# Two-layer transformer with differential attention, then grouped-query attention, and feed-forward blocks

A Trainium2 kernel in raw Bass, and a series of changes to it. Each change is traced through the code, then its result is given.

Each phase opens its SBUF buffers and semaphores through `scope` and runs one `nc.Block`, in which every engine has its own program and is ordered against the others only by semaphore counts. The sync queue loads most weights and most tables (gpsimd loads `b.sin` in `phase_diff_attention` and `phase_gqa_attention`), the scalar engine copies weights and evacuates PSUM, and gpsimd subtracts to form the low halves of the weights. In `phase_diff_attention` and `phase_gqa_attention` the tensor engine puts scores into PSUM banks from 0 up and sends its other products through a `Ring` that alternates between banks 6 and 7 under `full` and `free` counts. These two phases make eight passes, one per head or, in grouped-query attention, per pair of heads, each in ten steps over nine query tiles of 128, with a softmax that subtracts the maximum. Head outputs go to `g.o_save` in DRAM, and the output projection reads them back from there.

## The inputs

The reference program's inputs, by name, type and shape:

~~~text
x_prompt: float32 [1, 128, 1024]
x_sample: float32 [1, 1024, 1024]
cache_k_diff: float32 [1, 1, 8, 128, 128]
cache_v_diff: float32 [1, 1, 8, 128, 128]
cache_k_gqa: float32 [1, 1, 4, 128, 64]
cache_v_gqa: float32 [1, 1, 4, 128, 64]
c: float32 [1, 1024]
c_ctx: float32 [1024]
mod_w: float32 [2, 1024, 6144]
mod_b: float32 [2, 6144]
norm_attn: float32 [2, 1024]
norm_ffn: float32 [2, 1024]
w_qkv_diff: float32 [1, 1024, 3072]
w_o_diff: float32 [1, 1024, 1024]
lambda_diff: float32 [1, 4, 64]
subln_diff: float32 [1, 128]
w_qkv_gqa: float32 [1, 1024, 1536]
w_o_gqa: float32 [1, 1024, 1024]
q_norm_gqa: float32 [1, 64]
k_norm_gqa: float32 [1, 64]
w_up: float32 [2, 1024, 5632]
conv_w: float32 [2, 3, 5632]
conv_b: float32 [2, 5632]
w_down: float32 [2, 2816, 1024]
final_norm: float32 [1024]
~~~

## The kernel

This version passes the check below. Parts that the changes do not touch are left out, as marked.

~~~python
from collections import namedtuple
from contextlib import ExitStack
import numpy as np
import concourse.bass as bass
from concourse import mybir
F32 = mybir.dt.float32
F32R = mybir.dt.float32r
ALU = mybir.AluOpType
ACT = mybir.ActivationFunctionType
AX = mybir.AxisListType
P = 128
D = 1024
KC = D // P
NS = 1024
NP = 128
T = NS + NP
TT = T // P
NB = 384
NN = T // NB
PAST = 128
EPS = 1e-6
GRID_W = 64
HEADS = 8
DH = 64
SCALE = DH ** -0.5
KW = PAST + NS + NP
QT = NS // P
NKEY = PAST + NS
D_FF = 2816
FC = D_FF // P
GROUPS = FC // 2
PADT = NS + 1 + NP
WORK = 6
LAMBDA_INIT = 0.2
SH_A, SC_A, G_A, SH_F, SC_F, G_F = (KC * i for i in range(6))
NMOD = 6 * KC
# ... lines 37 to 45 left out
class Ring:
    def __init__(self, before, per_head, names, head):
        self.names = {n: i for i, n in enumerate(names)}
        assert len(self.names) == len(names)
# ... lines 50 to 65 left out
    def wait_earlier_read(self, eng, free):
        for n in (self.before - 2, self.before - 1):
            eng.wait_ge(free[WORK + n % 2], self.index * (self.per_head // 2) + n // 2 + 1)
def wait_both(eng, first, second):
    values = [w[1] if isinstance(w[1], int) else eng.to_reg(w[1]) for w in (first, second)]
    for (sem, _), value in zip((first, second), values):
        eng.wait_ge(sem, value)
class Chain:
    def __init__(self, eng, sem, value=0):
        self.eng, self.sem, self.value = eng, sem, value
    def __call__(self, ins):
        ins.then_inc(self.sem, 1)
        self.value = self.value + 1
        self.eng.wait_ge(self.sem, self.value)
def chunks(ap):
    return ap.rearrange("(k p) n -> p k n", p=P)
class Shared:
    pass
def build(nc, a):
    ctx = ExitStack()
    g = Shared()
    g.nc, g.a, g.stack, g.norm_sems, g.out_sems, g.ffn_sems = nc, a, ctx, {}, {}, {}
    with ctx:
        sb = lambda n, s, d=F32: ctx.enter_context(nc.sbuf_tensor(n, s, d))
        g.PS = ctx.enter_context(nc.psum_tensor("psum", [P, 8, 512], F32))
        g.ident = sb("ident", [P, P])
        g.ones_d = sb("ones_d", [P, 1])
        g.ones_v = sb("ones_v", [P, 1])
# ... lines 94 to 101 left out
        g.x_save = nc.dram_tensor("x_save", [P, KC, T], F32, kind="Internal").ap()
        g.o_save = nc.dram_tensor("o_save", [HEADS, P, T], F32, kind="Internal").ap()
        g.k_save = nc.dram_tensor("k_save", [2, P, 2, KW], F32, kind="Internal").ap()
        g.v_save = nc.dram_tensor("v_save", [2, P, (KW // P) * P], F32, kind="Internal").ap()
        with ExitStack() as s:
            g.x = s.enter_context(nc.sbuf_tensor("x_a", [P, KC, T], F32))
            phase_input(g)
            phase_norm(g, 0)
        for layer in range(2):
            with ExitStack() as s:
                (phase_diff_attention, phase_gqa_attention)[layer](g)
            with ExitStack() as s:
                g.x = s.enter_context(nc.sbuf_tensor(f"x_{layer}", [P, KC, T], F32))
# ... lines 115 to 121 left out
PC_C, PC_CTX, PC_NA, PC_NF, PC_FIN, PC_SUB, PC_QN, PC_KN = 0, 8, 16, 32, 48, 56, 57, 58
PC_MB = P
PC_CW = 2 * P
PC_CB = PC_CW + 2 * 3 * 2 * FC
def scope(g, name, sbufs, sems, shared=None):
    s = ExitStack()
    held = {n: s.enter_context(g.nc.sbuf_tensor(f"{name}_{n}", shape, dt)) for n, (shape, dt) in sbufs.items()}
    for n in sems.split():
        if shared is None:
            held[n] = s.enter_context(g.nc.semaphore(f"{name}_{n}"))
        else:
            if n not in shared:
                shared[n] = g.stack.enter_context(g.nc.semaphore(n))
            held[n] = shared[n]
    return namedtuple("Phase", held)(**held), s
def phase_input(g):
    nc, a, PS = g.nc, g.a, g.PS
    b, stack = scope(g, "in", {
        "rows": ([P, 5, P], F32), "xn": ([P, 3, D], F32), "sc": ([P, KC, 32], F32),
        "mw": ([P, 4, 2048], F32), "mrow": ([P, 2, 512], F32), "lrow": ([P, 4, DH], F32),
        "lprod": ([P, 2, DH], F32), "lsum": ([P, 2], F32), "lexp": ([P, 2], F32)},
# ... lines 143 to 146 left out
    with stack, nc.Block() as block:
        @block.sync
        def _(sp):
            sp.wait_ge(b.zeroed, 1)
            R = b.rows
# ... lines 152 to 300 left out
        def _(act):
            for k in range(KC):
                if k >= 2:
                    act.wait_ge(b.acc_d, a0 + max(1, k - 2))
                act.activation(b.sq[:, k % 2, :], g.x[:, k, :], ACT.Square).then_inc(b.sq_d, 1)
            for k in range(KC):
                act.wait_ge(b.xr_d, k0 + k + 1)
                for lo, hi, cond in segments:
                    last = act.activation(g.Hh[:, k, lo:hi], b.xr[:, k % 2, lo:hi], ACT.Identity,
                                          bias=g.mod[:, shift + k, cond:cond + 1], scale=g.coef[:, which, k, cond:cond + 1])
                last.then_inc(b.hi_d, 1)
# ... lines 312 to 336 left out
        def _(pool):
            pool.wait_ge(b.ms_d, which + 1)
            pool.tensor_tensor(b.r[:, :], b.ms[:, :], g.half[:, 0:TT], ALU.pow).then_inc(b.r_d, 1)
            for k in range(KC):
                pool.wait_ge(b.full_d, k0 + k + 1)
                pool.wait_ge(b.hi_d, k0 + k + 1)
                pool.tensor_tensor(g.Hl[:, k, :], b.full[:, k % 2, :], g.Hh[:, k, :].bitcast(F32), ALU.subtract)\
                    .then_inc(b.lo_d, 1)
        @block.tensor
        def _(pe):
            pe.wait_ge(b.acc_d, a0 + KC - 1)
            for t in range(TT):
                last = pe.matmul(PS[:, 0, t:t + 1], b.acc[:, t * P:(t + 1) * P], g.ones_d[:, :], start=True, stop=True)
            last.then_inc(b.stat, 1)
            pe.wait_ge(b.r_d, which + 1)
            for t in range(TT):
                last = pe.matmul(PS[:, 1 + t // 3, (t % 3) * P:(t % 3 + 1) * P], b.r[:, t:t + 1].to_broadcast([P, P]),
                                 g.ident[:, :], start=True, stop=True)
            last.then_inc(b.bc, 1)
        @block.sync
        def _(sp):
            if not ffn:
                sp.dma_start(g.x_save, g.x[:, :, :]).then_inc(b.saved, 16)
                sp.wait_ge(b.saved, 16 * (layer + 1))
# ... lines 361 to 380 left out
        def _(sp):
            for k in range(HEADS):
                if k >= 2:
                    sp.wait_ge(b.o_lo, k0 + k - 1)
                sp.dma_start(b.o[:, k % 2, :], g.o_save[k]).then_inc(o_in[k % 2], 16)
            sp.dma_start(g.x[:, :, :], g.x_save).then_inc(b.x_in, 16)
# ... lines 387 to 397 left out
            def w_hi(m):
                act.wait_ge(w_in[m % 2], i0 + (16 if layer == 0 else 64) * (m // 2 + 1))
                if m >= 2:
                    act.wait_ge(b.mm, b0 + 3 * (m - 1))
                act.activation(b.wh[:, m % 2, :, :], b.wr[:, m % 2, :, :], ACT.Copy).then_inc(b.w_hi, 1)
# ... lines 403 to 414 left out
        def _(pool):
            for m in range(KC):
                pool.wait_ge(b.w_hi, k0 + m + 1)
                pool.tensor_tensor(b.wl[:, m % 2, :, :], b.wr[:, m % 2, :, :], b.wh[:, m % 2, :, :].bitcast(F32),
                                   ALU.subtract).then_inc(b.w_lo, 1)
        @block.tensor
        def _(pe):
            pe.wait_ge(b.o_lo, k0 + HEADS)
            for m in range(KC):
                pe.wait_ge(b.w_lo, k0 + m + 1)
                for n in range(NN):
                    if m >= 2:
                        pe.wait_ge(b.added, b0 + 3 * (m - 2) + n + 1)
                    linear_bank(g, pe, 3 * (m % 2) + n, b.wh[:, m % 2], b.wl[:, m % 2], n).then_inc(b.mm, 1)
        @block.vector
        def _(dve):
            for k in range(HEADS):
                dve.wait_ge(b.o_hi, k0 + k + 1)
                dve.tensor_tensor(g.Hl[:, k, :], b.o[:, k % 2, :], g.Hh[:, k, :].bitcast(F32), ALU.subtract)\
                    .then_inc(b.o_lo, 1)
            dve.wait_ge(b.x_in, 16 * (layer + 1))
            for m in range(KC):
                for n in range(NN):
                    dve.wait_ge(b.mm, b0 + 3 * m + n + 1)
                    add_gated(g, dve, m, n, 3 * (m % 2) + n, gate).then_inc(b.added, 1)
# ... lines 440 to 445 left out
def phase_ffn(g, layer):
# ... lines 447 to 456 left out
    DN = KC * NN
# ... lines 458 to 487 left out
            def w_hi(i, j, fresh=False):
                act.wait_ge(w_in[j % 2], 16 * (2 * i + j // 2 + 1))
                if not fresh:
                    act.wait_ge(b.up_mm, 4 * i + j - 1)
                act.activation(b.wh[:, j % 2, :, :], b.wr[:, j % 2, :, :], ACT.Copy).then_inc(b.w_hi, 1)
# ... lines 493 to 525 left out
            def w_lo(i, j):
                pool.wait_ge(b.w_hi, 4 * i + j + 1)
                pool.tensor_tensor(b.wl[:, j % 2, :, :], b.wr[:, j % 2, :, :], b.wh[:, j % 2, :, :].bitcast(F32),
                                   ALU.subtract).then_inc(b.w_lo, 1)
# ... lines 530 to 631 left out
        def _(pe):
            for t in range(TT):
                if t >= 4:
                    pe.wait_ge(b.y_d, t - 3)
                for k in range(KC):
                    last = pe.transpose(PS[:, 2 * (t % 4) + k // 4, (k % 4) * P:(k % 4 + 1) * P],
                                        g.x[:, k, t * P:(t + 1) * P], g.ident[:, :])
                last.then_inc(b.xt, 1)
# ... lines 640 to 642 left out
        def _(act):
            act.dma_start(b.w[:, :], a.final_norm.partition_broadcast(P)).then_inc(b.w_in, 16)
            for t in range(TT):
                act.wait_ge(b.xt, t + 1)
                if t:
                    act.wait_ge(b.sq_d, t)
                act.activation(two(b.sq[:, :]), tile(t), ACT.Square, accum_out=b.ss[:, t:t + 1]).then_inc(b.sq_d, 1)
        @block.gpsimd
        def _(pool):
            for t in range(TT):
                pool.wait_ge(b.ms_d, t + 1)
                pool.tensor_tensor(b.r[:, t:t + 1], b.ms[:, t:t + 1], g.half[:, 0:1], ALU.pow).then_inc(b.r_d, 1)
# ... lines 655 to 670 left out
        def _(sp):
            for t in range(TT):
                sp.wait_ge(b.y_d, t + 1)
                dst = a.y_sample[0, t * P:(t + 1) * P, :] if t < QT else a.y_prompt[0, :, :]
                sp.dma_start(dst, b.y[:, t % 2, :]).then_inc(y_out[t % 2], 16)
            sp.wait_ge(b.y_out0, 16 * 5)
            sp.wait_ge(b.y_out1, 16 * 4)
# ... lines 678 to 682 left out
SWAP = 16 * 8
STACK = 16 * 4
# ... lines 685 to 700 left out
ROPE_STEPS = 5
def scores(g, pe, b, m, t):
    spans = [(n, n * NB, NB) for n in range(NN)] if t < QT else [(0, NKEY, P)]
    for n, key, width in spans:
        for q in (b.qsh, b.qsl):
            last = pe.matmul(g.PS[:, 3 * m + n, 0:width], q[:, m, t * P:(t + 1) * P], b.ks[:, m, key:key + width],
                             start=q is b.qsh, stop=q is b.qsl)
    return last
# ... lines 709 to 714 left out
TILES = QT + 1
STEPS = TILES + 1
def groups_of(t):
    return [(0, 3), (3, 3), (6, 3)] if t < QT else [(0, 1)]
PAIRS = [(0, 2), (2, 2), (4, 2), (6, 2), (8, 1)]
# ... lines 720 to 725 left out
def phase_diff_attention(g):
# ... lines 727 to 757 left out
    FIRST = [("W", "k", 0), ("W", "k", 1), ("W", "k", 2), ("ck",), ("ko",), ("W", "q", 0), ("W", "q", 1), ("W", "q", 2),
             ("W", "v", 0), ("W", "v", 1), ("W", "v", 2)]
    BODY = [u for s in range(STEPS) for u in step_uses(s, True)]
    LAST = [u for s in range(STEPS) for u in step_uses(s, False)]
    assert len(BODY) % 2 == 0
    AFTER_PV = len(BODY) - BODY.index(("PV", 4)) - 1
    UNIT = {"k": 0, "q": 1, "v": 2}
    SLOT = {"k": 1, "q": 0, "v": 0}
    COL = {"q": 0, "k": HEADS, "v": 2 * HEADS}
    def heads(eng, first, body):
        first(Ring(0, 0, FIRST, None))
        with eng.Fori(0, HEADS - 1) as h:
            body(h, Ring(len(FIRST), len(BODY), BODY, h), True)
        body(HEADS - 1, Ring(len(FIRST) + (HEADS - 1) * len(BODY), 0, LAST, 0), False)
    with stack, nc.Block() as block:
        @block.sync
        def _(sp):
            def load_w(h, x):
                if not (isinstance(h, int) and h == 0 and x == "k"):
                    sp.wait_ge(b.w_lo, 3 * h + UNIT[x])
                sp.dma_start(b.wr[:, :, :], w[:, :, bass.ds((COL[x] + h) * P, P)]).then_inc(b.w_in, 16)
            def one(ap, h):
                return ap[0, 0, bass.ds(h, 1)].rearrange("o s d -> (o s) d")
            def cached_keys(h):
                sp.dma_start(b.ck[:, :], one(a.cache_k_diff, h)).then_inc(b.ck_in, 16)
# ... lines 783 to 795 left out
            def stacks(h, fresh):
                if not fresh:
                    sp.wait_ge(b.s_mm, 2 * TILES * h)
                sp.wait_ge(b.rope, 2 * ROPE_STEPS * h + ROPE_STEPS)
                stack_keys(sp, b.ks, b, b.kst)
                sp.wait_ge(b.rope, 2 * ROPE_STEPS * h + 2 * ROPE_STEPS)
                stack_queries(sp, b, b.qst)
            def first(ring):
                load_w(0, "k")
                cached_keys(0)
                sp.dma_start(b.cos[:, :], a.rope_cos).then_inc(b.tab, 16)
                load_w(0, "q")
                swap_keys(0, ring, True)
                load_w(0, "v")
                new_keys(0, ring)
                swap_queries(0, ring, True)
                stacks(0, True)
            def body(h, ring, ahead):
                if ahead:
                    load_w(h + 1, "k")
                    cached_keys(h + 1)
                wait_both(sp, (b.full, ring.before + ring.index * ring.per_head - AFTER_PV), (b.v_out, 16 * h + 16))
                sp.dma_start(b.v[:, 0, :], one(a.cache_v_diff, h)).then_inc(b.cv_in, 16)
                if ahead:
                    load_w(h + 1, "q")
                ring.wait_read(sp, free, ("vt", 2))
                sp.dma_start(one(a.new_v_diff, h), b.v[:, KW // P - 1, :]).then_inc(b.v_out, 16)
                if ahead:
                    swap_keys(h + 1, ring, False)
                    new_keys(h + 1, ring)
                    load_w(h + 1, "v")
                    swap_queries(h + 1, ring, False)
                    stacks(h + 1, False)
            heads(sp, first, body)
            sp.wait_ge(b.ko_out, 16 * HEADS)
            sp.wait_ge(b.v_out, 16 * HEADS + 16)
        @block.scalar
        def _(act):
            def w_hi(h, x):
                n = 3 * h + UNIT[x]
                act.wait_ge(b.w_in, 16 * n + 16)
                act.activation(b.wh[:, SLOT[x], :, :], b.wr[:, :, :], ACT.Copy).then_inc(b.w_hi, 1)
            def copy_out(ring, use, dst, cols, parts=1):
                act.wait_ge(b.full, ring.done(use))
                src = PS[:, ring.bank(use), 0:cols]
                act.activation(dst, src.rearrange("p (n t) -> p n t", n=parts) if parts > 1 else src, ACT.Copy)\
                    .then_inc(free[ring.bank(use)], 1)
            def project(ring, x, n):
                dst, off = {"k": (b.k, PAST), "q": (b.q, 0), "v": (b.vt, 0)}[x]
                copy_out(ring, ("W", x, n), dst[:, off + n * NB:off + (n + 1) * NB], NB)
            def softmax(h, t):
                for m in range(2):
                    e = b.e0[:, t % 2, :] if m == 0 else b.e1[:, :]
                    act.wait_ge(b.nmax, 2 * (TILES * h + t) + m + 1)
                    act.activation(like_banks(e, t), banks(g, m, t), ACT.Exp, bias=b.nb[:, m:m + 1], scale=SCALE,
                                   accum_out=b.l[:, m:m + 1]).then_inc(b.exp, 1)
            def outputs(ring, h, p):
                n = PAIRS[p][1] * P
                if p:
                    ring.wait_read(act, free, ("BC", p - 1))
                act.wait_ge(b.full, ring.done(("PV", p)))
                act.activation(b.sq[:, 0:n], PS[:, ring.bank(("PV", p)), 0:n], ACT.Square)
                copy_out(ring, ("PV", p), b.o[:, 0:n], n)
# ... lines 859 to 873 left out
            def body(h, ring, ahead):
                for s in range(STEPS):
                    if s == 0 and ahead:
                        w_hi(h + 1, "k")
                    if s == 2 and ahead:
                        w_hi(h + 1, "q")
                    for use in step_uses(s, ahead):
                        if use[0] == "vt":
                            if use[1] == 0:
                                act.wait_ge(b.v_out, 16 * h + 16)
                            copy_out(ring, use, b.v[:, 1 + 3 * use[1]:4 + 3 * use[1], :], NB, 3)
                        if use[0] == "T":
                            t, (c0, n) = use[1], groups_of(use[1])[use[2]]
                            dst = b.pt[:, c0:c0 + n, (t % 2) * P:(t % 2 + 1) * P]
                            copy_out(ring, use, dst if n > 1 else dst[:, 0, :], n * P, n)
                    if s < TILES:
# ... lines 890 to 904 left out
        def _(pool):
            def w_lo(h, x):
                n = 3 * h + UNIT[x]
                pool.wait_ge(b.w_hi, n + 1)
                pool.tensor_tensor(b.wl[:, SLOT[x], :, :], b.wr[:, :, :], b.wh[:, SLOT[x], :, :].bitcast(F32), ALU.subtract)\
                    .then_inc(b.w_lo, 1)
# ... lines 911 to 914 left out
            def store(ring, h, p):
                t0, n = PAIRS[p]
                ring.wait_read(pool, free, ("BC", p))
                pool.dma_start(g.o_save[bass.ds(h, 1), :, t0 * P:(t0 + n) * P].rearrange("o p t -> (o p) t"), b.y[:, 0:n * P])\
                    .then_inc(b.y_out, 16)
            def first(ring):
                pool.memset(b.v[:, KW // P - 1, :], 0.0).then_inc(b.v_out, 16)
                pool.dma_start(b.sin[:, :], a.rope_sin).then_inc(b.y_out, 16)
                for x in "kqv":
                    w_lo(0, x)
            def body(h, ring, ahead):
                for s in range(STEPS):
                    if ahead and s in (0, 2, 5):
                        w_lo(h + 1, {0: "k", 2: "q", 5: "v"}[s])
                    for use in step_uses(s, ahead):
                        if use[0] == "ST":
                            root(ring, use[1])
                        if use[0] == "BC":
                            store(ring, h, use[1])
            heads(pool, first, body)
            pool.wait_ge(b.y_out, 16 * len(PAIRS) * HEADS + 16)
        @block.tensor
        def _(pe):
            def project(ring, h, x, n):
                if n == 0:
                    pe.wait_ge(b.w_lo, 3 * h + UNIT[x] + 1)
                ring.wait_free(pe, free, ("W", x, n))
                last = linear_bank(g, pe, ring.bank(("W", x, n)), b.wh[:, SLOT[x]], b.wl[:, SLOT[x]], n)
                last.then_inc(b.full, 1)
            def do(ring, h, use):
                what, bank = use[0], ring.bank(use)
# ... lines 946 to 953 left out
                elif what == "ck":
                    pe.wait_ge(b.ck_in, 16 * (h + 1) + 16 if ring.head is not None else 16)
                    last = pe.transpose(out[:, 0:P], b.ck[:, :], g.ident[:, :])
                elif what == "ko":
                    ring.wait_read(pe, free, ("W", "k", 2))
                    last = pe.transpose(out[:, 0:P], b.k[:, NKEY:KW], g.ident[:, :])
                elif what == "T":
                    t, (c0, n) = use[1], groups_of(use[1])[use[2]]
                    if use[2] == 0:
                        pe.wait_ge(b.prob, TILES * h + t + 1)
                    last = transposes(g, pe, bank, b.e0[:, t % 2, :], c0, n)
                elif what == "PV":
# ... lines 966 to 979 left out
                elif what == "BC":
                    pe.wait_ge(b.r_d, len(PAIRS) * h + use[1] + 1)
                    for i in range(PAIRS[use[1]][1]):
                        last = pe.matmul(out[:, i * P:(i + 1) * P], b.r[:, i:i + 1].to_broadcast([P, P]), g.ident[:, :],
                                         start=True, stop=True)
                last.then_inc(b.full, 1)
            def first(ring):
                for use in FIRST:
                    do(ring, 0, use)
            def body(h, ring, ahead):
                for s in range(STEPS):
                    if s == 0:
                        pe.wait_ge(b.kst, STACK * h + STACK)
                        pe.wait_ge(b.qst, 2 * STACK * h + 2 * STACK)
                    for m in range(2):
                        if s < TILES:
                            if s:
                                pe.wait_ge(b.exp, 2 * (TILES * h + s) + m - 1)
                            scores(g, pe, b, m, s).then_inc(b.s_mm, 1)
                    for use in step_uses(s, ahead):
                        do(ring, h, use)
            heads(pe, first, body)
        @block.vector
        def _(dve):
# ... lines 1004 to 1006 left out
                if x == "k":
                    dve.wait_ge(b.kswap, SWAP * h + SWAP)
                    rotate_and_split(link, dve, b.k, b.nkl, b.nkh, PAST, KW, b.cos, b.sin)
                else:
                    dve.wait_ge(b.qswap, SWAP * h + SWAP)
                    rotate_and_split(link, dve, b.q, b.nql, b.nqh, 0, T, b.cos, b.sin)
            dve.wait_ge(b.tab, 16)
            dve.wait_ge(b.y_out, 16)
            dve.tensor_scalar(b.wsub[:, :], g.par[:, PC_SUB:PC_SUB + 1], 1.0 - LAMBDA_INIT, None, ALU.mult).then_inc(b.sub, 1)
            dve.wait_ge(b.sub, 1)
            def first(ring):
                ring.wait_read(dve, free, ("ck",))
                ring.wait_read(dve, free, ("ko",))
                rope(0, "k")
                rope(0, "q")
            SOFT = 5
            def body(h, ring, ahead):
                for s in range(STEPS):
                    if s < TILES:
                        link = Chain(dve, b.soft, SOFT * (TILES * h + s))
                        for m in range(2):
                            dve.wait_ge(b.s_mm, 2 * (TILES * h + s) + m + 1)
                            link(dve.reduce_max(b.mx[:, m:m + 1], banks(g, m, s), AX.XY if s < QT else AX.X))
                            dve.tensor_scalar(b.nb[:, m:m + 1], b.mx[:, m:m + 1], -SCALE, None, ALU.mult).then_inc(b.nmax, 1)
# ... lines 1031 to 1033 left out
                    def mean_square(use):
                        n = PAIRS[use[1]][1]
                        dve.wait_ge(b.full, ring.done(use))
                        dve.tensor_scalar(b.ms[:, 0:n], PS[:, ring.bank(use), 0:n], EPS, None, ALU.add)\
                            .then_inc(free[ring.bank(use)], 1)
                    def normalise(use):
                        n = PAIRS[use[1]][1] * P
                        dve.wait_ge(b.full, ring.done(use))
                        dve.wait_ge(b.y_out, 16 * (len(PAIRS) * h + use[1] + 1))
                        dve.scalar_tensor_tensor(b.y[:, 0:n], b.o[:, 0:n], b.wsub[:, :], PS[:, ring.bank(use), 0:n],
                                                 ALU.mult, ALU.mult).then_inc(free[ring.bank(use)], 1)
                    if mean:
                        mean_square(mean[0])
                    if s < TILES:
                        e0, e1 = b.e0[:, s % 2, 0:keys(s)], b.e1[:, 0:keys(s)]
                        dve.wait_ge(b.exp, 2 * (TILES * h + s) + 2)
                        link(dve.reciprocal(b.rl[:, :], b.l[:, :]))
                        link(dve.tensor_scalar(b.c2[:, :], b.rl[:, 1:2], g.lam[:, 0:1], None, ALU.mult))
                        link(dve.tensor_scalar(e0, e0, b.rl[:, 0:1], None, ALU.mult))
                        dve.scalar_tensor_tensor(e0, e1, b.c2[:, :], e0, ALU.mult, ALU.add).then_inc(b.prob, 1)
                    if scale:
                        normalise(scale[0])
# ... lines 1056 to 1064 left out
            heads(dve, first, body)
def gqa_columns(ap, p):
    return ap[:, :, D + p * P:D + (p + 1) * P]
def phase_gqa_keys(g):
# ... lines 1069 to 1077 left out
    with stack, nc.Block() as block:
        @block.sync
        def _(sp):
# ... lines 1081 to 1084 left out
            load(1)
            sp.dma_start(b.cos[:, :], a.rope_cos).then_inc(b.tab, 16)
            sp.dma_start(b.sin[:, :], a.rope_sin).then_inc(b.tab, 16)
            for p in range(2):
                if p:
# ... lines 1090 to 1101 left out
                for m in range(2):
                    sp.dma_start(a.new_k_gqa[0, 0, 2 * p + m], b.ko[:, m * DH:(m + 1) * DH]).then_inc(b.saved, 16)
                    sp.dma_start(a.new_v_gqa[0, 0, 2 * p + m], b.v[:, KW // P - 1, m * DH:(m + 1) * DH]).then_inc(b.saved, 16)
                sp.wait_ge(b.cv_in, 32 * (p + 1))
                sp.dma_start(g.v_save[p], b.v[:, :, :].rearrange("p c d -> p (c d)")).then_inc(b.saved, 16)
# ... lines 1107 to 1110 left out
        def _(act):
            def w_hi(u):
                act.wait_ge(w_in[u % 2], 16 * (u // 2 + 1))
                act.activation(b.wh[:, u % 2, :, :], b.wr[:, u % 2, :, :], ACT.Copy).then_inc(b.w_hi, 1)
            w_hi(0)
            w_hi(1)
            for p in range(2):
                act.wait_ge(b.mm, 2 * p + 1)
                if p:
                    act.wait_ge(b.saved, 16 * 9)
                act.activation(b.k[:, PAST:KW].rearrange("p (n t) -> p n t", n=NN), PS[:, 0:3, 0:NB], ACT.Copy).then_inc(b.out, 1)
                act.wait_ge(b.out, 2 * p + 1)
                act.activation(b.sq[:, :], b.k[:, PAST:KW], ACT.Square).then_inc(b.sq_d, 1)
                act.wait_ge(b.kt, p + 1)
                act.activation(b.k[:, 0:PAST], PS[:, 6, 0:P], ACT.Copy).then_inc(b.k_d, 1)
# ... lines 1126 to 1184 left out
        def _(dve):
            dve.wait_ge(b.tab, 32)
            for p in range(2):
                dve.wait_ge(b.stat, p + 1)
# ... lines 1189 to 1203 left out
def phase_gqa_attention(g):
# ... lines 1205 to 1218 left out
    def step_uses(s, ahead1, ahead2):
        pair = {2: 0, 4: 1, 6: 2, 8: 3, 9: 4}
        u = []
        if s >= 1:
            u += [("T", s - 1, m, i) for i in range(len(groups_of(s - 1))) for m in range(2)]
        if ahead1 and s == 1:
            u += [("QS",)]
        if ahead1 and s == 3:
            u += [("QB", 0), ("QB", 1), ("QB", 2)]
        u += [("PV", pair[s])] if s in pair else []
        if ahead2 and s == STEPS - 1:
            u += [("W", n) for n in range(NN)]
        return u
    def listed(ahead1, ahead2):
        return [u for s in range(STEPS) for u in step_uses(s, ahead1, ahead2)]
    FIRST = [("W", 0), ("W", 1), ("W", 2), ("QS",), ("QB", 0), ("QB", 1), ("QB", 2), ("V", 0), ("V", 1), ("V", 2)]
    BODY, NEXT, LAST = listed(True, True), listed(True, False), listed(False, False)
# ... lines 1236 to 1245 left out
    with stack, nc.Block() as block:
        @block.sync
        def _(sp):
            def load_w(j):
                if not (isinstance(j, int) and j == 0):
                    sp.wait_ge(b.w_lo, j)
                for u in range(2):
                    col = DH * j + 4 * DH * (j // 4) + 4 * DH * u
                    sp.dma_start(b.wr[:, :, u, :], w[:, :, bass.ds(col, DH)]).then_inc(b.w_in, 16)
            def swap(j, ring):
                wait_both(sp, ring.read(free, ("QB", 1)), ring.read(free, ("QB", 2)))
                rope_swap(sp, b.nql[:, 0:NS].bitcast(F32), b.q[:, 0:NS], b.qswap)
            def pair(ap, p):
                return ap[bass.ds(p, 1)]
            def keys_in(j, p):
                sp.dma_start(b.ks[:, :, :].bitcast(F32), pair(g.k_save, p).rearrange("o p m t -> (o p) m t")).then_inc(b.kv_in, 16)
            def values_in(p):
                sp.dma_start(b.v[:, :, :].rearrange("p c d -> p (c d)"), pair(g.v_save, p).rearrange("o p n -> (o p) n"))\
                    .then_inc(b.kv_in, 16)
            def first(ring):
                load_w(0)
                sp.dma_start(b.cos[:, :], a.rope_cos).then_inc(b.tab, 16)
                load_w(1)
                keys_in(0, 0)
                values_in(0)
                swap(0, ring)
                sp.wait_ge(b.rope, ROPE_STEPS)
                stack_queries(sp, b, b.qst)
            def body(j, p, ring, ahead1, ahead2):
                if ahead2:
                    load_w(j + 2)
                if ahead1:
                    sp.wait_ge(b.qst, 2 * STACK * j + 2 * STACK)
                    swap(j + 1, ring)
                    sp.wait_ge(b.s_mm, 2 * TILES * j + 2 * TILES)
                    keys_in(j + 1, next_pair(j))
                    sp.wait_ge(b.rope, ROPE_STEPS * j + 2 * ROPE_STEPS)
                    stack_queries(sp, b, b.qst)
                    sp.wait_ge(b.full, ring.done(("PV", 4)))
                    values_in(next_pair(j))
            chunks_of_q(sp, first, body)
        @block.scalar
        def _(act):
            def w_hi(j):
                act.wait_ge(b.w_in, 32 * j + 32)
                act.activation(b.wh[:, :, :], b.wr[:, :, :, :].rearrange("p k u d -> p k (u d)"), ACT.Copy).then_inc(b.w_hi, 1)
            def copy_out(ring, use, dst, cols, parts=1):
                act.wait_ge(b.full, ring.done(use))
                src = PS[:, ring.bank(use), 0:cols]
                act.activation(dst, src.rearrange("p (n t) -> p n t", n=parts) if parts > 1 else src, ACT.Copy)\
                    .then_inc(free[ring.bank(use)], 1)
            def project(ring, use):
                copy_out(ring, use, b.q[:, use[1] * NB:(use[1] + 1) * NB], NB)
            def squares(j):
                act.activation(sq, b.q[:, :], ACT.Square).then_inc(b.sq_d, 1)
            def softmax(j, t):
                for m in range(2):
                    act.wait_ge(b.nmax, 2 * (TILES * j + t) + m + 1)
                    act.activation(like_banks(b.e[:, m, t % 2, :], t), banks(g, m, t), ACT.Exp, bias=b.nb[:, m:m + 1],
                                   scale=SCALE, accum_out=b.l[:, m:m + 1]).then_inc(b.exp, 1)
            def first(ring):
                w_hi(0)
                for n in range(NN):
                    project(ring, ("W", n))
                for n in (1, 2):
                    ring.wait_read(act, free, ("W", n))
                squares(0)
                w_hi(1)
                for n in range(NN):
                    act.wait_ge(b.rope, ROPE_STEPS)
                    copy_out(ring, ("V", n), b.q[:, n * NB:(n + 1) * NB], NB)
            def body(j, p, ring, ahead1, ahead2):
                for s in range(STEPS):
# ... lines 1319 to 1328 left out
                            copy_out(ring, use, dst if n > 1 else dst[:, 0, :], n * P, n)
                    if s < TILES:
                        softmax(j, s)
                    for use in step_uses(s, ahead1, ahead2):
                        if use[0] == "PV":
                            n = PAIRS[use[1]][1] * P
                            act.wait_ge(b.y_out, 16 * (len(PAIRS) * j + use[1] + 1))
                            copy_out(ring, use, b.y[:, 0:n], n)
                        if use[0] == "W":
                            project(ring, use)
            chunks_of_q(act, first, body)
        @block.gpsimd
        def _(pool):
            def w_lo(j):
                pool.wait_ge(b.w_hi, j + 1)
                pool.tensor_tensor(b.wl[:, :, :], b.wr[:, :, :, :].rearrange("p k u d -> p k (u d)"), b.wh[:, :, :].bitcast(F32),
                                   ALU.subtract).then_inc(b.w_lo, 1)
            def root(ring):
                ring.wait_read(pool, free, ("QS",))
                pool.tensor_tensor(b.r[:, :, :].rearrange("p a b -> p (a b)"), b.ms[:, :, :].rearrange("p a b -> p (a b)"),
                                   g.half[:, 0:1].to_broadcast([P, 2 * TT]), ALU.pow).then_inc(b.r_d, 1)
            def first(ring):
                pool.dma_start(b.sin[:, :], a.rope_sin).then_inc(b.y_out, 16)
                pool.memset(b.rl[:, :], 0.0).then_inc(b.prob, 1)
                w_lo(0)
                root(ring)
                w_lo(1)
            def body(j, p, ring, ahead1, ahead2):
                for s in range(STEPS):
                    if s < TILES:
                        pool.wait_ge(b.rl_d, TILES * j + s + 1)
                        pool.tensor_tensor(b.mark[:, :], b.rl[:, 0:1], b.rl[:, 1:2], ALU.mult)
                        for m in range(2):
                            e = b.e[:, m, s % 2, 0:keys(s)]
                            pool.tensor_scalar(e, e, b.rl[:, m:m + 1], None, ALU.mult).then_inc(b.prob, 1)
                    if ahead1 and s == 1:
                        root(ring)
                    if ahead2 and s == 2:
                        w_lo(j + 2)
                    for use in step_uses(s, ahead1, ahead2):
                        if use[0] == "PV":
                            t0, n = PAIRS[use[1]]
                            ring.wait_read(pool, free, use)
                            pool.dma_start(g.o_save[bass.ds(j, 1), :, t0 * P:(t0 + n) * P].rearrange("o p t -> (o p) t"),
                                           b.y[:, 0:n * P]).then_inc(b.y_out, 16)
            chunks_of_q(pool, first, body)
            pool.wait_ge(b.y_out, 16 * len(PAIRS) * HEADS + 16)
        @block.tensor
        def _(pe):
            def do(ring, j, use):
                what, bank = use[0], ring.bank(use)
                ring.wait_free(pe, free, use)
                out = PS[:, bank, :]
                if what in "WV":
                    if use[1] == 0:
                        pe.wait_ge(b.w_lo, (j + 3 if ring.head is not None else 1 + (what == "V")))
                    last = linear_bank(g, pe, bank, b.wh, b.wl, use[1])
                elif what == "QS":
                    pe.wait_ge(b.sq_d, j + 2 if ring.head is not None else 1)
                    for t in range(TT):
                        last = pe.matmul(out[:, 2 * t:2 * t + 2], sq[:, t * P:(t + 1) * P], g.ones_h[:, :], start=True, stop=True)
                elif what == "QB":
                    pe.wait_ge(b.r_d, j + 2 if ring.head is not None else 1)
                    for i in range(3):
                        last = broadcast_heads(g, pe, out[:, i * P:(i + 1) * P], b.r[:, 3 * use[1] + i, :])
                elif what == "T":
                    _, t, m, i = use
                    if i == 0:
                        pe.wait_ge(b.prob, 2 * (TILES * j + t) + m + 2)
                    c0, n = groups_of(t)[i]
                    last = transposes(g, pe, bank, b.e[:, m, t % 2, :], c0, n)
                elif what == "PV":
                    t0, n = PAIRS[use[1]]
                    t = t0 + n - 1
                    for m in range(2):
                        ring.wait_read(pe, free, ("T", t, m, len(groups_of(t)) - 1))
                    nk = keys(t0) // P
                    for c in range(nk):
                        for m in range(2):
                            last = pe.matmul(out[m * DH:(m + 1) * DH, 0:n * P], b.v[:, value_chunk(t0, c), m * DH:(m + 1) * DH],
                                             b.pt[:, m, c, 0:n * P], start=c == 0, stop=c == nk - 1)
                last.then_inc(b.full, 1)
            def first(ring):
                for use in FIRST:
                    do(ring, 0, use)
            def body(j, p, ring, ahead1, ahead2):
                for s in range(STEPS):
                    if s == 0:
                        pe.wait_ge(b.kv_in, 32 * j + 32)
                        pe.wait_ge(b.qst, 2 * STACK * j + 2 * STACK)
                    for m in range(2):
                        if s < TILES:
                            if s:
                                pe.wait_ge(b.exp, 2 * (TILES * j + s) + m - 1)
                            scores(g, pe, b, m, s).then_inc(b.s_mm, 1)
                    for use in step_uses(s, ahead1, ahead2):
                        do(ring, j, use)
            chunks_of_q(pe, first, body)
        @block.vector
        def _(dve):
            def mean_square(ring):
                dve.wait_ge(b.full, ring.done(("QS",)))
                dve.tensor_scalar(b.ms[:, :, :].rearrange("p a b -> p (a b)"), PS[:, ring.bank(("QS",)), 0:2 * TT], EPS, None,
                                  ALU.add).then_inc(free[ring.bank(("QS",))], 1)
            def normalise(ring):
                for n in range(NN):
                    use, s = ("QB", n), slice(n * NB, (n + 1) * NB)
                    dve.wait_ge(b.full, ring.done(use))
                    dve.scalar_tensor_tensor(b.q[:, s], b.q[:, s], g.par[:, PC_QN:PC_QN + 1], PS[:, ring.bank(use), 0:NB],
                                             ALU.mult, ALU.mult).then_inc(free[ring.bank(use)], 1)
            def rope(j):
                dve.wait_ge(b.qswap, SWAP * j + SWAP)
                rotate_and_split(Chain(dve, b.rope, ROPE_STEPS * j), dve, b.q, b.nql, b.nqh, 0, T, b.cos, b.sin)
            dve.wait_ge(b.tab, 16)
            dve.wait_ge(b.y_out, 16)
            def first(ring):
                mean_square(ring)
                normalise(ring)
                rope(0)
            def body(j, p, ring, ahead1, ahead2):
                for s in range(STEPS):
                    if s < TILES:
                        link = Chain(dve, b.soft, 2 * (TILES * j + s))
                        for m in range(2):
                            dve.wait_ge(b.s_mm, 2 * (TILES * j + s) + m + 1)
                            link(dve.reduce_max(b.mx[:, m:m + 1], banks(g, m, s), AX.XY if s < QT else AX.X))
                            dve.tensor_scalar(b.nb[:, m:m + 1], b.mx[:, m:m + 1], -SCALE, None, ALU.mult).then_inc(b.nmax, 1)
                    for use in step_uses(s, ahead1, ahead2):
                        if use[0] == "T" and use[2] == 1:
                            t, (c0, n) = use[1], groups_of(use[1])[use[3]]
                            dve.wait_ge(b.full, ring.done(use))
                            dst, src = b.pt[:, 1, c0:c0 + n, (t % 2) * P:(t % 2 + 1) * P], PS[:, ring.bank(use), 0:n * P]
                            if t % 2 == 0 and use[3] == 0:
                                if t:
                                    dve.wait_ge(b.full, ring.done(("PV", t // 2 - 1)))
                            dve.tensor_copy(dst, src.rearrange("p (c q) -> p c q", c=n)).then_inc(free[ring.bank(use)], 1)
                    if s < TILES:
                        dve.wait_ge(b.exp, 2 * (TILES * j + s) + 2)
                        dve.wait_ge(b.prob, 2 * (TILES * j + s) + 1)
                        dve.reciprocal(b.rl[:, :], b.l[:, :]).then_inc(b.rl_d, 1)
                    if ahead1 and s == 1:
                        mean_square(ring)
                    if ahead1 and s == 3:
                        normalise(ring)
                    if ahead1 and s == 6:
                        rope(j + 1)
            chunks_of_q(dve, first, body)
INPUTS = ["x_prompt", "x_sample", "cache_k_diff", "cache_v_diff", "cache_k_gqa", "cache_v_gqa", "c", "c_ctx", "mod_w",
          "mod_b", "norm_attn", "norm_ffn", "w_qkv_diff", "w_o_diff", "lambda_diff", "subln_diff", "w_qkv_gqa",
          "w_o_gqa", "q_norm_gqa", "k_norm_gqa", "w_up", "conv_w", "conv_b", "w_down", "final_norm"]
OUTPUTS = {"y_prompt": (1, NP, D), "y_sample": (1, NS, D), "new_k_diff": (1, 1, 8, NP, P), "new_v_diff": (1, 1, 8, NP, P),
           "new_k_gqa": (1, 1, 4, NP, DH), "new_v_gqa": (1, 1, 4, NP, DH)}
def kernel(**inputs):
    import concourse.bacc as bacc
    from concourse.bass_utils import run_bass_kernel_spmd
    nc = bacc.Bacc("TRN2", target_bir_lowering=False, num_devices=1)
    arrays = {n: np.ascontiguousarray(inputs[n]) for n in INPUTS}
    arrays["rope_cos"], arrays["rope_sin"] = rope_tables()
    tensors = {n: nc.dram_tensor(n, v.shape, F32, kind="ExternalInput").ap() for n, v in arrays.items()}
    for n, shape in OUTPUTS.items():
        tensors[n] = nc.dram_tensor(n, shape, F32, kind="ExternalOutput").ap()
    build(nc, namedtuple("Arrays", tensors)(**tensors))
    r = run_bass_kernel_spmd(nc, [arrays], core_ids=[0])
    return tuple(r.results[0][n] for n in OUTPUTS)
~~~

## The check

Each version is built for the chip and then run in the instruction-level simulator with its race detector on. The run must end, and the outputs must be finite and agree with the reference within bounds. A version can fail by a data race (a PSUM bank conflict among them), a semaphore race, a deadlock, NaN or inf, wrong values, a read of memory that it has not written, or a refusal by the build. The simulator fills memory that was never written with NaN and refuses most reads of bytes that still belong to an earlier tile.

## Change 1, to the kernel above

This one passes the check and is taken as given; later changes start from it.

~~~diff
--- before.py
+++ after.py
@@ -1,5 +1,5 @@
-from collections import namedtuple
 from contextlib import ExitStack
+from types import SimpleNamespace
 import numpy as np
 import concourse.bass as bass
 from concourse import mybir
@@ -79,12 +79,9 @@
         self.eng.wait_ge(self.sem, self.value)
 def chunks(ap):
     return ap.rearrange("(k p) n -> p k n", p=P)
-class Shared:
-    pass
 def build(nc, a):
     ctx = ExitStack()
-    g = Shared()
-    g.nc, g.a, g.stack, g.norm_sems, g.out_sems, g.ffn_sems = nc, a, ctx, {}, {}, {}
+    g = SimpleNamespace(nc=nc, a=a, stack=ctx, norm_sems={}, out_sems={}, ffn_sems={})
     with ctx:
         sb = lambda n, s, d=F32: ctx.enter_context(nc.sbuf_tensor(n, s, d))
         g.PS = ctx.enter_context(nc.psum_tensor("psum", [P, 8, 512], F32))
@@ -125,15 +122,17 @@
 PC_CB = PC_CW + 2 * 3 * 2 * FC
 def scope(g, name, sbufs, sems, shared=None):
     s = ExitStack()
-    held = {n: s.enter_context(g.nc.sbuf_tensor(f"{name}_{n}", shape, dt)) for n, (shape, dt) in sbufs.items()}
+    b = SimpleNamespace()
+    for n, (shape, dt) in sbufs.items():
+        b.__dict__[n] = s.enter_context(g.nc.sbuf_tensor(f"{name}_{n}", shape, dt))
     for n in sems.split():
         if shared is None:
-            held[n] = s.enter_context(g.nc.semaphore(f"{name}_{n}"))
+            b.__dict__[n] = s.enter_context(g.nc.semaphore(f"{name}_{n}"))
         else:
             if n not in shared:
                 shared[n] = g.stack.enter_context(g.nc.semaphore(n))
-            held[n] = shared[n]
-    return namedtuple("Phase", held)(**held), s
+            b.__dict__[n] = shared[n]
+    return b, s
 def phase_input(g):
     nc, a, PS = g.nc, g.a, g.PS
     b, stack = scope(g, "in", {
@@ -814,7 +813,7 @@
                 if ahead:
                     load_w(h + 1, "k")
                     cached_keys(h + 1)
-                wait_both(sp, (b.full, ring.before + ring.index * ring.per_head - AFTER_PV), (b.v_out, 16 * h + 16))
+                wait_both(sp, (b.full, ring.before + ring.index * ring.per_head - AFTER_PV), (b.v_out, 16 * h))
                 sp.dma_start(b.v[:, 0, :], one(a.cache_v_diff, h)).then_inc(b.cv_in, 16)
                 if ahead:
                     load_w(h + 1, "q")
@@ -828,7 +827,7 @@
                     stacks(h + 1, False)
             heads(sp, first, body)
             sp.wait_ge(b.ko_out, 16 * HEADS)
-            sp.wait_ge(b.v_out, 16 * HEADS + 16)
+            sp.wait_ge(b.v_out, 16 * HEADS)
         @block.scalar
         def _(act):
             def w_hi(h, x):
@@ -1484,9 +1483,11 @@
     nc = bacc.Bacc("TRN2", target_bir_lowering=False, num_devices=1)
     arrays = {n: np.ascontiguousarray(inputs[n]) for n in INPUTS}
     arrays["rope_cos"], arrays["rope_sin"] = rope_tables()
-    tensors = {n: nc.dram_tensor(n, v.shape, F32, kind="ExternalInput").ap() for n, v in arrays.items()}
+    a = SimpleNamespace()
+    for n, v in arrays.items():
+        a.__dict__[n] = nc.dram_tensor(n, v.shape, F32, kind="ExternalInput").ap()
     for n, shape in OUTPUTS.items():
-        tensors[n] = nc.dram_tensor(n, shape, F32, kind="ExternalOutput").ap()
-    build(nc, namedtuple("Arrays", tensors)(**tensors))
+        a.__dict__[n] = nc.dram_tensor(n, shape, F32, kind="ExternalOutput").ap()
+    build(nc, a)
     r = run_bass_kernel_spmd(nc, [arrays], core_ids=[0])
     return tuple(r.results[0][n] for n in OUTPUTS)
~~~

## Change 2, on top of change 1

~~~diff
--- before.py
+++ after.py
@@ -803,6 +803,7 @@
                 load_w(0, "k")
                 cached_keys(0)
                 sp.dma_start(b.cos[:, :], a.rope_cos).then_inc(b.tab, 16)
+                sp.dma_start(b.sin[:, :], a.rope_sin).then_inc(b.tab, 16)
                 load_w(0, "q")
                 swap_keys(0, ring, True)
                 load_w(0, "v")
@@ -879,7 +880,7 @@
                     for use in step_uses(s, ahead):
                         if use[0] == "vt":
                             if use[1] == 0:
-                                act.wait_ge(b.v_out, 16 * h + 16)
+                                act.wait_ge(b.v_out, 16 * h)
                             copy_out(ring, use, b.v[:, 1 + 3 * use[1]:4 + 3 * use[1], :], NB, 3)
                         if use[0] == "T":
                             t, (c0, n) = use[1], groups_of(use[1])[use[2]]
@@ -917,8 +918,6 @@
                 pool.dma_start(g.o_save[bass.ds(h, 1), :, t0 * P:(t0 + n) * P].rearrange("o p t -> (o p) t"), b.y[:, 0:n * P])\
                     .then_inc(b.y_out, 16)
             def first(ring):
-                pool.memset(b.v[:, KW // P - 1, :], 0.0).then_inc(b.v_out, 16)
-                pool.dma_start(b.sin[:, :], a.rope_sin).then_inc(b.y_out, 16)
                 for x in "kqv":
                     w_lo(0, x)
             def body(h, ring, ahead):
@@ -931,7 +930,7 @@
                         if use[0] == "BC":
                             store(ring, h, use[1])
             heads(pool, first, body)
-            pool.wait_ge(b.y_out, 16 * len(PAIRS) * HEADS + 16)
+            pool.wait_ge(b.y_out, 16 * len(PAIRS) * HEADS)
         @block.tensor
         def _(pe):
             def project(ring, h, x, n):
@@ -992,8 +991,9 @@
                         pe.wait_ge(b.qst, 2 * STACK * h + 2 * STACK)
                     for m in range(2):
                         if s < TILES:
-                            if s:
-                                pe.wait_ge(b.exp, 2 * (TILES * h + s) + m - 1)
+                            n = 2 * (TILES * h + s) + m - 1
+                            if not (isinstance(n, int) and n < 1) and (s or m):
+                                pe.wait_ge(b.exp, n)
                             scores(g, pe, b, m, s).then_inc(b.s_mm, 1)
                     for use in step_uses(s, ahead):
                         do(ring, h, use)
@@ -1264,6 +1264,7 @@
             def first(ring):
                 load_w(0)
                 sp.dma_start(b.cos[:, :], a.rope_cos).then_inc(b.tab, 16)
+                sp.dma_start(b.sin[:, :], a.rope_sin).then_inc(b.tab, 16)
                 load_w(1)
                 keys_in(0, 0)
                 values_in(0)
@@ -1331,7 +1332,7 @@
                     for use in step_uses(s, ahead1, ahead2):
                         if use[0] == "PV":
                             n = PAIRS[use[1]][1] * P
-                            act.wait_ge(b.y_out, 16 * (len(PAIRS) * j + use[1] + 1))
+                            act.wait_ge(b.y_out, 16 * (len(PAIRS) * j + use[1]))
                             copy_out(ring, use, b.y[:, 0:n], n)
                         if use[0] == "W":
                             project(ring, use)
@@ -1347,8 +1348,6 @@
                 pool.tensor_tensor(b.r[:, :, :].rearrange("p a b -> p (a b)"), b.ms[:, :, :].rearrange("p a b -> p (a b)"),
                                    g.half[:, 0:1].to_broadcast([P, 2 * TT]), ALU.pow).then_inc(b.r_d, 1)
             def first(ring):
-                pool.dma_start(b.sin[:, :], a.rope_sin).then_inc(b.y_out, 16)
-                pool.memset(b.rl[:, :], 0.0).then_inc(b.prob, 1)
                 w_lo(0)
                 root(ring)
                 w_lo(1)
@@ -1371,7 +1370,7 @@
                             pool.dma_start(g.o_save[bass.ds(j, 1), :, t0 * P:(t0 + n) * P].rearrange("o p t -> (o p) t"),
                                            b.y[:, 0:n * P]).then_inc(b.y_out, 16)
             chunks_of_q(pool, first, body)
-            pool.wait_ge(b.y_out, 16 * len(PAIRS) * HEADS + 16)
+            pool.wait_ge(b.y_out, 16 * len(PAIRS) * HEADS)
         @block.tensor
         def _(pe):
             def do(ring, j, use):
@@ -1393,7 +1392,7 @@
                 elif what == "T":
                     _, t, m, i = use
                     if i == 0:
-                        pe.wait_ge(b.prob, 2 * (TILES * j + t) + m + 2)
+                        pe.wait_ge(b.prob, 2 * (TILES * j + t) + m + 1)
                     c0, n = groups_of(t)[i]
                     last = transposes(g, pe, bank, b.e[:, m, t % 2, :], c0, n)
                 elif what == "PV":
@@ -1417,7 +1416,7 @@
                         pe.wait_ge(b.qst, 2 * STACK * j + 2 * STACK)
                     for m in range(2):
                         if s < TILES:
-                            if s:
+                            if s or m:
                                 pe.wait_ge(b.exp, 2 * (TILES * j + s) + m - 1)
                             scores(g, pe, b, m, s).then_inc(b.s_mm, 1)
                     for use in step_uses(s, ahead1, ahead2):
@@ -1438,8 +1437,7 @@
             def rope(j):
                 dve.wait_ge(b.qswap, SWAP * j + SWAP)
                 rotate_and_split(Chain(dve, b.rope, ROPE_STEPS * j), dve, b.q, b.nql, b.nqh, 0, T, b.cos, b.sin)
-            dve.wait_ge(b.tab, 16)
-            dve.wait_ge(b.y_out, 16)
+            dve.wait_ge(b.tab, 32)
             def first(ring):
                 mean_square(ring)
                 normalise(ring)
@@ -1463,7 +1461,7 @@
                             dve.tensor_copy(dst, src.rearrange("p (c q) -> p c q", c=n)).then_inc(free[ring.bank(use)], 1)
                     if s < TILES:
                         dve.wait_ge(b.exp, 2 * (TILES * j + s) + 2)
-                        dve.wait_ge(b.prob, 2 * (TILES * j + s) + 1)
+                        dve.wait_ge(b.prob, 2 * (TILES * j + s))
                         dve.reciprocal(b.rl[:, :], b.l[:, :]).then_inc(b.rl_d, 1)
                     if ahead1 and s == 1:
                         mean_square(ring)
~~~

The change moves both attention phases' `b.sin` loads to the sync queue under `tab`, drops the memsets of `b.v` and `b.rl`, and adjusts wait counts. Two things are to be checked: whether the `prob` counts in `phase_gqa_attention` still order `b.rl` and `b.e` without the memset's increment, and whether every remaining `y_out` and `tab` wait of `phase_diff_attention`'s vector queue is reachable and covers its table.

In `phase_gqa_attention` only the two `pool.tensor_scalar(e, e, b.rl[:, m:m + 1], None, ALU.mult)` of a step now raise `prob`, so tile `t` brings it to `2 * (TILES * j + t) + m + 1`, the value the transposes wait for. `dve.reciprocal` waits for `2 * (TILES * j + s)`, when both products of the previous tile have read `b.rl`, and it writes both columns before `rl_d` lets gpsimd read. These counts hold without the memset.

In `phase_diff_attention` the sync queue issues the `b.cos` and `b.sin` loads on adjacent lines, and each adds 16 to `tab`. The vector queue keeps `dve.wait_ge(b.tab, 16)`. The Trainium skill's DMA page says a transfer's engines post their increments separately, so two transfers in flight can fill one count together. Sixteen of 32 proves neither table, and `rotate_and_split` reads both.

The next line, `dve.wait_ge(b.y_out, 16)`, is a second fault: only `store` still raises `y_out`, and `store` follows `normalise`, which sits behind this wait. The `tab` wait stands first in the queue, so its ambiguous count is met first.

Verdict: it fails with a semaphore race.

Result: the version failed with a semaphore race.

~~~text
SemaphoreRace: DVE (I-2960) waits for semaphore $134 da_tab >= 16, which can be met by SP (I-881) (incremented it to 16) and also by SP (I-882) (incremented it to 32): on hardware the wait may pass after either.
~~~

## Change 3, on top of change 1

~~~diff
--- before.py
+++ after.py
@@ -803,6 +803,7 @@
                 load_w(0, "k")
                 cached_keys(0)
                 sp.dma_start(b.cos[:, :], a.rope_cos).then_inc(b.tab, 16)
+                sp.dma_start(b.sin[:, :], a.rope_sin).then_inc(b.tab, 16)
                 load_w(0, "q")
                 swap_keys(0, ring, True)
                 load_w(0, "v")
@@ -813,7 +814,7 @@
                 if ahead:
                     load_w(h + 1, "k")
                     cached_keys(h + 1)
-                wait_both(sp, (b.full, ring.before + ring.index * ring.per_head - AFTER_PV), (b.v_out, 16 * h))
+                wait_both(sp, (b.full, ring.before + ring.index * ring.per_head - AFTER_PV), (b.v_out, 16 * h + 16))
                 sp.dma_start(b.v[:, 0, :], one(a.cache_v_diff, h)).then_inc(b.cv_in, 16)
                 if ahead:
                     load_w(h + 1, "q")
@@ -827,7 +828,7 @@
                     stacks(h + 1, False)
             heads(sp, first, body)
             sp.wait_ge(b.ko_out, 16 * HEADS)
-            sp.wait_ge(b.v_out, 16 * HEADS)
+            sp.wait_ge(b.v_out, 16 * HEADS + 16)
         @block.scalar
         def _(act):
             def w_hi(h, x):
~~~

The change adds a sync-queue load of `b.sin` counted on `tab` in `phase_diff_attention`, keeps the gpsimd load of `b.sin`, and raises two `v_out` waits by 16. Two things are to be checked: whether the two loads that write `b.sin` are ordered against each other and before `rotate_and_split` reads it, and whether `tab` at 16 proves that `b.cos` has fully landed.

`pool.dma_start(b.sin[:, :], a.rope_sin)` is issued on the gpsimd queue right after the memset and counts on `y_out`. The added `sp.dma_start(b.sin[:, :], a.rope_sin)` is issued on the sync queue after `load_w(0, "k")`, which skips its wait for head 0, `cached_keys(0)` and the `b.cos` load. Neither queue has waited for anything from the other, and the Trainium skill's DMA page says only a completion semaphore orders transfers. Two unordered writes therefore meet in all of `b.sin`. Both carry the same table, so the bytes end the same whichever write lands last. Before `rotate_and_split` reads, `dve.wait_ge(b.y_out, 16)` covers only the gpsimd load.

`tab` receives 16 from `b.cos` and 16 from the new load, both in flight together, while the vector queue waits for 16. Increments of both can make up that count, so it does not prove that `b.cos` has landed: a second fault. The write collision is met first, because it exists once both loads are issued, whereas `tab` becomes ambiguous only through their completion increments.

Verdict: it fails with a data race.

Result: the version failed with a data race.

~~~text
RaceCondition: Single-core race (core 0)
WRITE(da_sin) without proper synchronization with prior op WRITE(da_sin) that updates da_y_out to 16, but this WRITE only waited on da_y_out >= 0. Both are SDMA packets (numbered per (queue, engine) ring, over the whole run, in the order their producers registered them): prior is packets on SWDGE queue 0 (qPoolDynamic) engines 0,1,2,3,4,5,6,7,8,9,10,11,12,13,14,15 (#9 on engine 0); current is packets on HWDGE queue of SP (qSPDynamicHW) engines 0,1,2,3,4,5,6,7,8,9,10,11,12,13,14,15 (#68 on engine 0): different DMA queues, and nothing but a waited semaphore orders packets across queues. Remedy:  [cut]
[cut]
~~~

## Change 4, on top of change 1

~~~diff
--- before.py
+++ after.py
@@ -813,7 +813,7 @@
                 if ahead:
                     load_w(h + 1, "k")
                     cached_keys(h + 1)
-                wait_both(sp, (b.full, ring.before + ring.index * ring.per_head - AFTER_PV), (b.v_out, 16 * h))
+                wait_both(sp, (b.full, ring.before + ring.index * ring.per_head - AFTER_PV), (b.v_out, 16 * h + 16))
                 sp.dma_start(b.v[:, 0, :], one(a.cache_v_diff, h)).then_inc(b.cv_in, 16)
                 if ahead:
                     load_w(h + 1, "q")
@@ -827,7 +827,7 @@
                     stacks(h + 1, False)
             heads(sp, first, body)
             sp.wait_ge(b.ko_out, 16 * HEADS)
-            sp.wait_ge(b.v_out, 16 * HEADS)
+            sp.wait_ge(b.v_out, 16 * HEADS + 16)
         @block.scalar
         def _(act):
             def w_hi(h, x):
~~~

The change raises by 16 the two sync-queue waits on `v_out` in `phase_diff_attention`, one in each head's `body` and one after `heads`. Two things are to be checked: whether the memset and the earlier heads' stores bring `v_out` to `16 * h + 16` before head `h` issues its own store, and whether `16 * HEADS + 16` equals the total of all `v_out` increments.

`pool.memset(b.v[:, KW // P - 1, :], 0.0).then_inc(b.v_out, 16)` opens the gpsimd program and waits for nothing. Every head's store to `new_v_diff` adds another 16. When head `h` reaches its wait, the memset and `h` stores supply `16 * h + 16`: 16 for head 0, 128 for head 7. Those stores stand earlier on the same sync queue, each already released by its own `ring.wait_read(sp, free, ("vt", 2))`, so their landing needs nothing behind this wait. Head `h`'s own store is issued after the wait and cannot contribute to it. The count therefore has one meaning, that the memset and all earlier stores are complete, and it is always reached. The scalar queue asks for the same value before it copies new values into `b.v`.

After `heads`, the increments total 16 from the memset and 8 stores of 16, which is 144. The final wait is `16 * HEADS + 16`, also 144. With equality no increment can be missing when it passes, and the Trainium skill's DMA page says the full count means all data has landed. The last head's store is included.

Verdict: it passes the check.

Result: the version passed the check.
